# A change to a kernel

A Trainium2 kernel in raw Bass. Each change is traced through the code before it is run; then its result is given, and at the end why.

## The inputs

From the reference program:

~~~python
D_MODEL = 1024
BATCH = 1
SEQ = 1024
DEPTH = 1
CHUNK = 64
POOL_WINDOWS = (2, 4, 8, 16)
POOL_GROUP = 64
D_POOL = POOL_GROUP * len(POOL_WINDOWS)
N_HEADS = 8
HEAD_DIM = 64
D_ATTN = N_HEADS * HEAD_DIM
N_PREV_CHUNKS = 8
BAND = (N_PREV_CHUNKS + 1) * CHUNK
REL_CLIP = 128
N_REL = 2 * REL_CLIP + 1
D_CONV = 256
CONV_WIDTH = 31
D_FF = 4 * D_MODEL
N_BRANCH = 3
IN_SIZES = (D_POOL, D_ATTN, D_ATTN, D_ATTN, 2 * D_CONV, N_BRANCH * D_MODEL)
IN_SPLITS = tuple(int(v) for v in np.cumsum(IN_SIZES)[:-1])
D_IN = int(sum(IN_SIZES))
ALPHA = (2.0 * DEPTH) ** 0.25
BETA = (8.0 * DEPTH) ** -0.25
LN_EPS = 1e-5
NEG_INF = -1e30
kernel_name = "hybrid_chunk_causal_pool_attn_conv_block"
_drawn_inputs = setup_inputs
def setup_inputs(seed: int = 0) -> dict:
    key = jax.random.key(seed)
    ks = jax.random.split(key, 26)
    L, D = DEPTH, D_MODEL
    def nrm(k, shape, scale):
        return jax.random.normal(k, shape, jnp.float32) * scale
    return {
        'x': nrm(ks[0], (BATCH, SEQ, D), 1.0),
        'c': nrm(ks[1], (BATCH, D), 1.0),
        'w_ada': nrm(ks[2], (L, D, 6 * D), 0.5 * D ** -0.5),
        'b_ada': nrm(ks[3], (L, 6 * D), 0.02),
        'w_in': nrm(ks[4], (L, D, D_IN), D ** -0.5),
        'b_gate': nrm(ks[5], (L, N_BRANCH * D), 0.1),
        'w_pool': nrm(ks[6], (L, len(POOL_WINDOWS), POOL_GROUP, POOL_GROUP), POOL_GROUP ** -0.5),
        'pool_scale': 1.0 + nrm(ks[7], (L, D_POOL), 0.1),
        'rel_bias': nrm(ks[8], (L, N_HEADS, N_REL), 0.1),
        'conv_w': nrm(ks[9], (L, CONV_WIDTH, D_CONV), CONV_WIDTH ** -0.5),
        'conv_b': nrm(ks[10], (L, D_CONV), 0.02),
        'conv_ln_g': 1.0 + nrm(ks[11], (L, D_CONV), 0.05),
        'conv_ln_b': nrm(ks[12], (L, D_CONV), 0.02),
        'w_br_pool': nrm(ks[13], (L, D_POOL, D), BETA * D_POOL ** -0.5),
        'w_br_attn': nrm(ks[14], (L, D_ATTN, D), BETA * D_ATTN ** -0.5),
        'w_br_conv': nrm(ks[15], (L, D_CONV, D), BETA * D_CONV ** -0.5),
        'w_o': nrm(ks[16], (L, D, D), BETA * D ** -0.5),
        'ln_mix_g': 1.0 + nrm(ks[17], (L, D), 0.05),
        'ln_mix_b': nrm(ks[18], (L, D), 0.02),
        'w_ff1': nrm(ks[19], (L, D, D_FF), D ** -0.5),
        'b_ff1': nrm(ks[20], (L, D_FF), 0.02),
        'w_ff2': nrm(ks[21], (L, D_FF, D), BETA * D_FF ** -0.5),
        'b_ff2': nrm(ks[22], (L, D), 0.02),
        'ln_ff_g': 1.0 + nrm(ks[23], (L, D), 0.05),
        'ln_ff_b': nrm(ks[24], (L, D), 0.02),
    }
def setup_inputs(seed=0):
    import zlib
    import numpy as np
    out = dict(_drawn_inputs(seed))
    spreads = {}
    factors = {'b_ada': 3.627,
     'b_gate': 8.0,
     'pool_scale': 8.0,
     'rel_bias': 31.624,
     'conv_b': 8.0,
     'conv_ln_g': 34.385,
     'conv_ln_b': 64.0,
     'w_br_attn': 3.407,
     'ln_mix_b': 2.924,
     'b_ff1': 8.0,
     'b_ff2': 8.0,
     'ln_ff_b': 2.849}
    for name, (base, spread) in spreads.items():
        noise = np.random.default_rng([zlib.crc32(name.encode()), seed]).standard_normal(out[name].shape)
        drawn = base * np.exp(spread * noise) if base else spread * noise
        out[name] = __import__('jax').numpy.asarray(drawn.astype(out[name].dtype))
    for name, factor in factors.items():
        out[name] = (out[name] * factor).astype(out[name].dtype)
    return out
~~~

## The kernel

This version passes the check below. Parts that the changes do not touch are left out, as marked.

~~~python
import concourse.bass as bass
from concourse import mybir
from contextlib import ExitStack
SEQ = 1024
D = 1024
P = 128
KT = D // P
ST = SEQ // P
HALF = 512
D_POOL, D_ATTN, D_CONV = 256, 512, 256
CHUNK, N_PREV = 64, 8
HEADS, HEAD_DIM = 8, 64
# ... lines 13 to 16 left out
D_FF = 4 * D
# ... lines 18 to 26 left out
C_GATE = C_CONV + 2 * D_CONV
R_ADA, R_GATE, R_FF1 = 0, 48, 72
R_CONVB, R_CLNG, R_CLNB, R_PSC = 104, 106, 108, 110
ROWS_A, ROWS_C = 112, 2 * TAPS
N_P1 = 6
N_GATE0 = N_P1 + 3 * PAIRS
N_FF0 = N_GATE0 + 4 * KT
PLAIN = 4
FF_BLOCKS = D_FF // P
FF_PAIRS = FF_BLOCKS // 2
FIRST_PAIR = PLAIN // 2
PRODUCTS = 7
RAWS = 4
SLOTS = 8
# ... lines 41 to 46 left out
def trunk_layer(nc, x, c, w_ada, b_ada, w_in, b_gate, w_pool, pool_scale, rel_bias, conv_w, conv_b,
# ... lines 48 to 51 left out
    KB = 1024
    base = (nc.sbuf_base + 63) // 64 * 64
    top = nc.sbuf_usable_end
    def at(name, shape, dt, offset):
        size = 4
        for n in shape[1:]:
            size *= n
        assert base + offset + size <= top, (name, base + offset + size - top)
        return nc.alloc_sbuf_tensor_at(name, shape, dt, offset=base + offset)
    act_hi = at("act_hi", [P, KT, SEQ], f32r, 0)
    act_lo = at("act_lo", [P, KT, SEQ], f32r, 32 * KB)
    mid = at("mid", [P, KT, SEQ], f32, 64 * KB)
    w_raw = [at(f"w_raw{i}", [P, KT, P], f32, (96 + 4 * i) * KB) for i in range(2)]
    w_hi = [at(f"w_hi{i}", [P, KT, P], f32r, (104 + 4 * i) * KB) for i in range(2)]
    w_lo = [at(f"w_lo{i}", [P, KT, P], f32r, (112 + 4 * i) * KB) for i in range(2)]
    X = 120 * KB
# ... lines 68 to 85 left out
    h_pad = at("h_pad", [P, 2, PAD + SEQ], f32, X + 83 * KB + 512)
    z_pool = mid[:, 0:2, :]
    w_pool_bd = at("w_pool_bd", [P, 2, P], f32, X + 92 * KB)
    sq = at("sq", [P, 2, SEQ], f32, X + 64 * KB)
    conv_sig = [at(f"conv_sig{i}", [P, SEQ], f32, X + (72 + 4 * i) * KB) for i in range(2)]
    conv_std = conv_sig[1]
    br_hi = at("br_hi", [P, KT, SEQ], f32r, X)
    br_lo = at("br_lo", [P, KT, SEQ], f32r, X + 32 * KB)
# ... lines 94 to 99 stand in the diff
    tmp = [at(f"tmp{i}", [P, D], f32, X + (84 + 4 * i) * KB) for i in range(2)]
    mix_tmp = [at(f"mix_tmp{i}", [P, D], f32, (96 + 4 * i) * KB) for i in range(2)]
    gate_mix = at("gate_mix", [P, D], f32, X + 92 * KB)
# ... lines 103 to 109 stand in the diff
    set_hi = [at(f"set_hi{i}", [P, PRODUCTS, KT // 2, P], f32r, (64 + 28 * i) * KB) for i in range(2)]
    set_lo = [at(f"set_lo{i}", [P, PRODUCTS, KT // 2, P], f32r, (78 + 28 * i) * KB) for i in range(2)]
    pair_raw = [at(f"pair_raw{i}", [P, KT, 2 * P], f32, X + (80 - 8 * i) * KB) for i in range(2)]
    s_raw = at("s_raw", [P, 4, KT // 2, P], f32, X + 64 * KB)
    p1_copy, u2, u3, u4 = (at(n, [P, HALF], f32, X + (48 + 2 * i) * KB)
                           for i, n in enumerate(("p1_copy", "u2", "u3", "u4")))
    h_buf = [at(f"h_buf{i}", [P, 2, SEQ], f32, X + (88 - 32 * i) * KB) for i in range(2)]
    def slot_at(j):
        return (64 + 12 * j) * KB if j < 2 else ((j - 2) * 12 * KB if j < 7 else X)
    w2_hi = [at(f"w2_hi{j}", [P, D], f32r, slot_at(j)) for j in range(SLOTS)]
# ... lines 120 to 138 left out
    cols = little("cols", [P, ROWS_A + ROWS_C])
# ... lines 140 to 148 left out
    bn = little("bn", [P, 12])
    mean_var = little("mean_var", [P, ST, 2])
    rstd = little("rstd", [P, ST])
# ... lines 152 to 157 stand in the diff
    out_rows = out[0].rearrange("(t p) d -> t p d", p=P)
    ada_view = w_ada[0].rearrange("(p k) n -> p k n", k=8)
    win_view = w_in[0].rearrange("(k p) n -> p k n", p=P)
    resid_rows = resid_dram.rearrange("(t p) d -> t p d", p=P)
    wff1_view = w_ff1[0].rearrange("(k p) n -> p k n", p=P)
# ... lines 163 to 165 left out
    def win_col(n):
# ... lines 167 to 170 left out
        pair, part = divmod(n - N_P1, 3)
# ... lines 172 to 174 left out
    with ExitStack() as ctx:
        ps = ctx.enter_context(nc.psum_tensor("ps", [P, 8, HALF], f32))
        def sem(name):
            return ctx.enter_context(nc.semaphore(name))
        def banks(b, n=2):
            return ps[:, b:b + n, :].rearrange("p b n -> p (b n)")
        def f(ap):
            return ap.bitcast(f32)
# ... lines 183 to 185 left out
        w_arrived = [sem(f"w_arrived{i}") for i in range(2)]
        pool_w_in, rel_in, rel_stored = sem("pool_w_in"), sem("rel_in"), sem("rel_stored")
        bias_in = [sem(f"bias_in{i}") for i in range(2)]
        row_in = [sem(f"row_in{i}") for i in range(2)]
# ... lines 190 to 198 left out
        w_hi_done, w_lo_done = sem("w_hi_done"), sem("w_lo_done")
        row_hi_done, row_lo_done = sem("row_hi_done"), sem("row_lo_done")
# ... lines 201 to 220 left out
        centred1, x2_end_done = sem("centred1"), sem("x2_end_done")
        mg_hi_done, mg_lo_done = sem("mg_hi_done"), sem("mg_lo_done")
        mix_done, mix_free, res_done, x1_done = sem("mix_done"), sem("mix_free"), sem("res_done"), sem("x1_done")
        x2t_done, x2_tmp_done, x2_hi_done, x2_lo_done = (
            sem("x2t_done"), sem("x2_tmp_done"), sem("x2_hi_done"), sem("x2_lo_done"))
        ff2b_scaled, x1_scaled, mix_scaled, y_scaled = (
            sem("ff2b_scaled"), sem("x1_scaled"), sem("mix_scaled"), sem("y_scaled"))
# ... lines 228 to 235 stand in the diff
        pair_relu, pair_sq = sem("pair_relu"), sem("pair_sq")
        k_in = [sem(f"k_in{i}") for i in range(RAWS)]
# ... lines 238 to 244 left out
        def block_used(n):
            if n < N_P1:
                return z_done, 8 + n + 1
            pair, part = divmod(n - N_P1, 3)
            return h_done, 6 * pair + 2 * part + 2
        W0_GATES = 16 * N_GATE0 // 2
        LAST = KT - 1
        N_LAST = N_GATE0 + 4 * LAST
        W0_LAST = [W0_GATES + 32 * LAST, W0_GATES + 64 * LAST]
# ... lines 254 to 259 stand in the diff
            return 3 * (p - FIRST_PAIR + 1)
        def prods_before(p):
            return PRODUCTS * (p - FIRST_PAIR)
        def posts_before(p):
            return PRODUCTS * (p - FIRST_PAIR)
        def h_before(p):
            return 2 * (p - FIRST_PAIR)
# ... lines 267 to 289 left out
        def _(sp):
            def load_block(n):
                if n >= 2:
                    sp.wait_ge(w_lo_done, n - 1)
                c0 = win_col(n)
                sp.dma_start(w_raw[n % 2][:, :, :], win_view[:, :, c0:c0 + P]).then_inc(w_arrived[n % 2], 16)
# ... lines 296 to 356 left out
            def load_branches(slot, col):
                for k0, k1, view in ((0, 2, brp_view), (2, 6, bra_view), (6, 8, brc_view)):
                    sp.dma_start(w_raw[slot][:, k0:k1, :], view[:, :, bass.ds(col, P)]).then_inc(w_arrived[slot], 16)
            sp.wait_ge(w_lo_done, N_GATE0 + 2)
            load_branches((N_GATE0 + 3) % 2, 0)
            with sp.Fori(2, KT) as j_next:
                j = j_next - 1
                first = [sp.snap(j * P + (C_GATE + b * D)) for b in range(3)]
                cut = [sp.snap(j * 4 + (N_GATE0 + b - 1)) for b in range(4)]
                for b in range(4):
                    sp.wait_ge(w_lo_done, cut[b])
                    slot = (N_GATE0 + b) % 2
                    if b < 3:
                        sp.dma_start(w_raw[slot][:, :, :], win_view[:, :, bass.ds(first[b], P)])\
                            .then_inc(w_arrived[slot], 16)
# ... lines 372 to 377 left out
            def load_row(q, src):
                sp.dma_start(row_raw[q % 2][:, :], src).then_inc(row_in[q % 2], 16)
# ... lines 380 to 382 left out
            sp.wait_ge(w_lo_done, N_LAST - 1)
            load_branches(0, LAST * P)
            for b in range(3):
                c0 = C_GATE + b * D + LAST * P
                sp.wait_ge(w_lo_done, N_LAST + b)
                sp.dma_start(w_raw[(b + 1) % 2][:, :, :], win_view[:, :, c0:c0 + P]).then_inc(w_arrived[(b + 1) % 2], 16)
            for q in range(2, KT):
                if q in (4, 7):
                    n = 0 if q == 4 else 1
                    sp.wait_ge(w_lo_done, N_FF0 + n - 1)
# ... lines 393 to 398 stand in the diff
            for i in range(ST):
                sp.wait_ge(mg_lo_done, i + 1)
# ... lines 401 to 403 left out
            def load_pair(p):
                if p < FIRST_PAIR + 2:
                    if p == FIRST_PAIR:
# ... lines 407 to 413 stand in the diff
                    .then_inc(pair_in[p % 2], 16)
            def store_plain(n):
                sp.wait_ge(sq_done, n + 1)
                sp.dma_start(h_dram[n * P:(n + 1) * P, :], h_buf[0][:, n % 2, :]).then_inc(plain_stored[n % 2], 16)
            def store_pair(p):
                for i in range(2):
                    sp.wait_ge(pair_sq, h_before(p) + 1 + i)
                    sp.dma_start(h_dram[(2 * p + i) * P:(2 * p + i + 1) * P, :], h_buf[p % 2][:, i, :])\
                        .then_inc(h_stored[p % 2], 16)
            def load_k(q):
# ... lines 424 to 440 stand in the diff
            load_pair(FIRST_PAIR + 1)
            store_plain(2)
            store_plain(3)
            for p in range(FIRST_PAIR, FF_PAIRS):
                if p + 2 < FF_PAIRS:
                    load_pair(p + 2)
                if p == FF_PAIRS - 1:
                    sp.wait_ge(set_lo_done, sets_ready(p))
                    for n in range(2):
                        sp.wait_ge(plain_stored[n], 16 * PLAIN // 2)
# ... lines 451 to 463 stand in the diff
                sp.dma_start(out_rows[t], y_tmp[t % 2][:, :]).then_inc(stored[t % 2], 16)
            for q in range(FF_BLOCKS + SLOTS, 2 * FF_BLOCKS):
                load_k(q)
# ... lines 467 to 469 left out
            for h in range(2):
                cs = slice(h * HALF, (h + 1) * HALF)
# ... lines 472 to 483 left out
        def ff_arrived(n):
            return W0_FF[n % 2] + 16 * (n // 2 + 1)
# ... lines 486 to 488 left out
        def _(pool):
# ... lines 490 to 514 left out
            def window_mean(c, half, total):
                rows = slice(64 * half, 64 * half + 64)
                first = total[rows, 0:16]
# ... lines 518 to 560 left out
            pool.wait_ge(ln_in, 32)
            for t in range(ST + 1):
                if t < ST - 1:
# ... lines 564 to 576 stand in the diff
                    nc.gpsimd.tensor_tensor(row, row, ff2_bias[:, :], ALU.add).then_inc(res_done, 1)
                    pool.wait_ge(res_done, t)
            for t in range(ST - 1):
                pool.wait_ge(y_scaled, t + 1)
                tile = y_tmp[t % 2][:, :]
                nc.gpsimd.tensor_tensor(tile, tile, ln_b2[:, :], ALU.add).then_inc(y_ready, 1)
# ... lines 583 to 598 left out
        def _(act):
            def copy(out, in_, **kw):
                return nc.scalar.activation(out, in_, ACT.Copy, **kw)
            def cut_hi(n):
                act.wait_ge(w_arrived[n % 2], arrived(n))
                if n >= 2:
                    act.wait_ge(*block_used(n - 2))
                copy(w_hi[n % 2][:, :, :], w_raw[n % 2][:, :, :]).then_inc(w_hi_done, 1)
# ... lines 607 to 642 left out
            def take_half(pair, r):
                hz = 6 * pair + r
                part, half = divmod(r, 2)
# ... lines 646 to 683 left out
            for a in range(N_STEPS + 2):
                pair, i = divmod(a, STEPS)
                if a < N_STEPS:
                    col, cs = a % (2 * STEPS), prob_cols(i)
                    act.wait_ge(biased, a + 1)
                    nc.scalar.activation(probs[a % 2][:, cs], probs[a % 2][:, cs], ACT.Exp,
                                         bias=neg_max[:, col:col + 1], scale=-1.0,
# ... lines 691 to 712 left out
                if pool_mix_unit(a) is not None:
                    t, half = divmod(pool_mix_unit(a), 2)
# ... lines 715 to 732 left out
            for t in range(2):
                act.wait_ge(cnormed, 2 if t == 1 else 1)
                nc.scalar.activation(conv_sig[t][:, :], mid[:, 6 + t, :], ACT.Sigmoid,
                                     bias=cols[:, R_CLNB + t:R_CLNB + t + 1],
# ... lines 737 to 740 left out
            def gate_sigmoid(j, b, src):
                nc.scalar.activation(gate[b][:, :], src, ACT.Sigmoid,
                                     bias=cols[:, bass.ds(j + (R_GATE + 8 * b), 1)]).then_inc(sig_done, 1)
# ... lines 744 to 754 left out
            def gate_half_step(j, b):
                act.wait_ge(g_done, j * 3 + (b + 1 - EARLY))
                if b == 0:
                    act.wait_ge(w_lo_done, j * 4 + (N_GATE0 + 2))
                gate_sigmoid(j, b, banks(2 * (b % 2)))
            def cut_hi_into(slot, count):
                act.wait_ge(w_arrived[slot], count)
                copy(w_hi[slot][:, :, :], w_raw[slot][:, :, :]).then_inc(w_hi_done, 1)
# ... lines 763 to 776 left out
            def cut_row_hi(k):
                act.wait_ge(row_in[k % 2], 16 * (k // 2 + 1))
                copy(br_hi[:, k, :], row_raw[k % 2][:, :]).then_inc(row_hi_done, 1)
            def cut_merged_hi(k):
                act.wait_ge(merged_step, 3 * (k + 1))
                copy(act_hi[:, k, :], mid[:, k, :]).then_inc(mg_hi_done, 1)
            act.wait_ge(y_done, 3 * KT)
            act.wait_ge(merged_step, 3 * LAST)
            copy(tmp[1][:, :], banks(2)).then_inc(y2_saved, 1)
# ... lines 786 to 793 left out
            cut_hi_into(0, ff_arrived(0))
# ... lines 795 to 798 left out
            gate_sigmoid(LAST, 2, banks(0))
            for k in range(1, KT):
                cut_merged_hi(k)
            cut_hi_into(1, ff_arrived(1))
# ... lines 803 to 808 stand in the diff
            def modulate(q, k_end):
                act.wait_ge(x2t_done, q + 1)
                for k in range(k_end):
                    ins = nc.scalar.activation(tmp[q % 2][:, k * P:(k + 1) * P],
                                               banks(4 + 2 * (q % 2))[:, k * P:(k + 1) * P], ACT.Identity,
                                               bias=mod[:, 24 + k:25 + k], scale=mod[:, 32 + k:33 + k])
                ins.then_inc(x2_tmp_done, 1)
            def cut_x2_hi(q):
                act.wait_ge(x2_tmp_done, q + 1)
# ... lines 818 to 823 stand in the diff
                norm(first_norm(t), t, mix_tmp[t % 2][:, :])
                if t >= 1:
# ... lines 826 to 841 left out
            act.wait_ge(x2_end_done, 1)
            cut_x2_hi(ST - 1)
            scale_residual(ST - 1)
            def finish_plain(n):
                act.wait_ge(f1_done, n + 1)
# ... lines 847 to 857 stand in the diff
                act.wait_ge(t_added, i)
                copy(out, raw[:, :, :]).then_inc(t_hi_done, 1)
            def cut_set_hi(p):
                s = p % 2
                act.wait_ge(pair_in[s], 16 * ((p - FIRST_PAIR) // 2 + 1))
                if p == FIRST_PAIR:
                    act.wait_ge(spilled, 16 * ST)
                elif p == FIRST_PAIR + 1:
                    act.wait_ge(f1_done, PLAIN)
                    act.wait_ge(w_lo_done, N_FF0 + PLAIN)
                else:
                    act.wait_ge(prod_done, prods_before(p - 1))
                copy(set_hi[s][:, 0:2, :, :].rearrange("p i k n -> p (i k) n"), pair_raw[s][:, :, 0:P])\
                    .then_inc(set_hi_done, 1)
                copy(set_hi[s][:, 2, :, :], pair_raw[s][:, KT // 2:, P:2 * P]).then_inc(set_hi_done, 1)
            def cut_sums_hi(p):
                act.wait_ge(s_added, 4 * (p - FIRST_PAIR + 1))
                copy(set_hi[p % 2][:, 3:7, :, :], s_raw[:, :, :, :]).then_inc(set_hi_done, 1)
# ... lines 876 to 882 stand in the diff
            def finish_h(p, i):
                row, n = h_buf[p % 2][:, i, :], 2 * p + i
                act.wait_ge(post_done, posts_before(p) + 6 + i)
                nc.scalar.activation(row, row, ACT.Relu,
                                     bias=cols[:, R_FF1 + n:R_FF1 + n + 1]).then_inc(pair_relu, 1)
                act.wait_ge(pair_relu, h_before(p) + i + 1)
                nc.scalar.activation(row, row, ACT.Square).then_inc(pair_sq, 1)
            def cut_k_hi(q):
                s, rs = q % SLOTS, q % RAWS
                act.wait_ge(k_in[rs], 32 * (q // RAWS + 1))
                if q < SLOTS:
                    act.wait_ge(prod_done, prods_before(FF_PAIRS - 1 if q < 2 else FF_PAIRS))
                else:
                    act.wait_ge(k_used, q - SLOTS + 1)
# ... lines 897 to 914 stand in the diff
                save_first(p)
                if p + 1 < FF_PAIRS:
                    cut_sums_hi(p + 1)
# ... lines 918 to 921 left out
                if p + 1 == FF_PAIRS:
# ... lines 923 to 940 left out
        def _(dve):
# ... lines 942 to 946 left out
            def cut_lo(n):
                dve.wait_ge(w_hi_done, n + 1)
                nc.vector.tensor_tensor(w_lo[n % 2][:, :, :], w_raw[n % 2][:, :, :], f(w_hi[n % 2][:, :, :]),
                                        ALU.subtract).then_inc(w_lo_done, 1)
# ... lines 951 to 985 left out
            def gate_chunk(i):
                dve.wait_ge(reduced, i + 1)
                dve.wait_ge(ada_bias_in, 32)
                half = slice(i % 2 * HALF, i % 2 * HALF + HALF)
# ... lines 990 to 1025 left out
            def take_half_lo(pair, r):
                part, half = divmod(r, 2)
# ... lines 1028 to 1069 left out
            for a in range(N_STEPS + 1):
                pair, i = divmod(a, STEPS)
                if a < N_STEPS:
# ... lines 1073 to 1078 left out
                    bias = bias_rev[pair % 2][:, 0:width_of(i)][:, ::-1]
# ... lines 1080 to 1164 left out
            def cut_row_lo(k):
                dve.wait_ge(row_hi_done, k + 1)
                nc.vector.tensor_tensor(br_lo[:, k, :], row_raw[k % 2][:, :], f(br_hi[:, k, :]), ALU.subtract)\
                    .then_inc(row_lo_done, 1)
# ... lines 1169 to 1184 left out
            nc.vector.tensor_tensor(tmp[1][:, :], tmp[1][:, :], gate[2][:, :], ALU.mult).then_inc(y_used, 1)
# ... lines 1186 to 1189 left out
            def cut_x2(t):
                dve.wait_ge(x2_hi_done, t + 1)
                nc.vector.tensor_tensor(act_lo[:, :, t * P:(t + 1) * P],
                                        tmp[t % 2][:, :].rearrange("p (k s) -> p k s", s=P),
                                        f(act_hi[:, :, t * P:(t + 1) * P]), ALU.subtract).then_inc(x2_lo_done, 1)
# ... lines 1195 to 1197 left out
            def take_mix(t):
                dve.wait_ge(mix_done, t + 1)
                if t >= 2:
                    dve.wait_ge(x1_done, t - 1)
                nc.vector.tensor_tensor(mix_tmp[t % 2][:, :], banks(2 * (t % 2)), gate_mix[:, :], ALU.mult)\
                    .then_inc(mix_free, 1)
            def add_residual(t):
                row = mid[:, t, :]
                dve.wait_ge(mix_free, t + 1)
                dve.wait_ge(x_in[t], 32)
                link(nc.vector.scalar_tensor_tensor(out=row, in0=row, scalar=ALPHA, in1=mix_tmp[t % 2][:, :],
                                                    op0=ALU.mult, op1=ALU.add))
                stats(row, t)
            def second_stats(t):
                dve.wait_ge(x1_done, t + 1)
                stats(mid[:, t, :], t)
            for t in range(ST - 1):
                scratch = mix_tmp[t % 2][:, :]
                take_mix(t)
# ... lines 1217 to 1222 stand in the diff
                if t >= 1:
                    scale_bias(second_norm(t - 1), t - 1)
# ... lines 1225 to 1227 left out
            row = mid[:, t, :]
# ... lines 1229 to 1234 left out
            nc.vector.scalar_tensor_tensor(out=row, in0=row, scalar=mean_var[:, t, 0:1], in1=ln_g[:, :],
                                           op0=ALU.subtract, op1=ALU.mult).then_inc(centred1, 1)
# ... lines 1237 to 1239 left out
            nc.vector.scalar_tensor_tensor(out=row, in0=row, scalar=rstd[:, t:t + 1], in1=ln_b[:, :],
                                           op0=ALU.mult, op1=ALU.add).then_inc(x1_done, 1)
# ... lines 1242 to 1249 left out
            for k in range(KT // 2, KT):
                ins = nc.vector.tensor_scalar(tmp[t % 2][:, k * P:(k + 1) * P],
                                              banks(4 + 2 * (t % 2))[:, k * P:(k + 1) * P],
                                              mod[:, 32 + k:33 + k], mod[:, 24 + k:25 + k], ALU.mult, ALU.add)
# ... lines 1254 to 1279 stand in the diff
            def add_sums(p):
                s, n, lo, hi = p % 2, 4 * (p - FIRST_PAIR), slice(0, KT // 2), slice(KT // 2, KT)
                raw = pair_raw[s]
# ... lines 1283 to 1289 stand in the diff
                nc.vector.tensor_tensor(s_raw[:, 2], a11, a21, ALU.subtract).then_inc(s_added, 1)
                dve.wait_ge(s_added, n + 1)
                nc.vector.tensor_tensor(s_raw[:, 1], s_raw[:, 0], a11, ALU.subtract).then_inc(s_added, 1)
                dve.wait_ge(s_added, n + 3)
                nc.vector.tensor_tensor(s_raw[:, 3], a12, s_raw[:, 1], ALU.subtract).then_inc(s_added, 1)
            def cut_set_lo(p):
                s, n = p % 2, sets_ready(p - 1)
                dve.wait_ge(set_hi_done, n + 1)
                nc.vector.tensor_tensor(set_lo[s][:, 0:2, :, :].rearrange("p i k n -> p (i k) n"),
                                        pair_raw[s][:, :, 0:P],
                                        f(set_hi[s][:, 0:2, :, :]).rearrange("p i k n -> p (i k) n"),
                                        ALU.subtract).then_inc(set_lo_done, 1)
                dve.wait_ge(set_hi_done, n + 2)
                nc.vector.tensor_tensor(set_lo[s][:, 2, :, :], pair_raw[s][:, KT // 2:, P:2 * P],
                                        f(set_hi[s][:, 2, :, :]), ALU.subtract).then_inc(set_lo_done, 1)
            def cut_sums_lo(p):
                s = p % 2
                dve.wait_ge(set_hi_done, sets_ready(p))
                dve.wait_ge(s_added, 4 * (p - FIRST_PAIR + 1))
                nc.vector.tensor_tensor(set_lo[s][:, 3:7, :, :], s_raw[:, :, :, :], f(set_hi[s][:, 3:7, :, :]),
                                        ALU.subtract).then_inc(set_lo_done, 1)
            def post(p, i):
# ... lines 1312 to 1316 left out
                if i == 0:
                    dve.wait_ge(p1_saved, p - FIRST_PAIR + 1)
                elif i == 3:
                    if p < FIRST_PAIR + 2:
                        for m in range(2):
                            dve.wait_ge(plain_stored[m], 16 * PLAIN // 2)
                    else:
                        dve.wait_ge(h_stored[p % 2], 32 * ((p - FIRST_PAIR) // 2))
                dve.wait_ge(post_done, n + i)
                nc.vector.tensor_tensor(out, ps[:, prod_bank(p, prod), :], other[:, :], ALU.add).then_inc(post_done, 1)
            def scale_k(q):
                rs = q % RAWS
                dve.wait_ge(k_in[rs], 32 * (q // RAWS + 1))
                nc.vector.tensor_tensor(w2_raw[rs][:, :], w2_raw[rs][:, :], gate_ff[:, :], ALU.mult)\
                    .then_inc(w2_scaled, 1)
            def cut_k_lo(q):
                s, rs = q % SLOTS, q % RAWS
                dve.wait_ge(k_hi_done, 2 * q + 1)
                nc.vector.tensor_tensor(h_lo[s][:, :], h_raw[rs][:, :], f(h_hi[s][:, :]), ALU.subtract)
                dve.wait_ge(k_hi_done, 2 * q + 2)
# ... lines 1337 to 1349 stand in the diff
                else:
                    scale_k(0)
                    scale_k(1)
                post(p, 0)
                if p + 1 < FF_PAIRS:
                    cut_set_lo(p + 1)
                post(p, 1)
                if p + 1 < FF_PAIRS:
# ... lines 1358 to 1367 left out
            def take_tile(t):
                if t == 3:
                    dve.wait_ge(k_used, FF_BLOCKS)
# ... lines 1371 to 1381 left out
            def last_tile():
                t = ST - 1
                row, tile = resid[:, t, :], y_tmp[t % 2]
# ... lines 1385 to 1430 left out
        def _(pe):
            def product(out, parts, first, last):
                (sh, sl), (mh, ml) = parts
                nc.tensor.matmul(out, sh, mh, start=first, stop=False)
                nc.tensor.matmul(out, sh, ml, start=False, stop=False)
                return nc.tensor.matmul(out, sl, mh, start=False, stop=last)
            def act_part(k, cs):
                return act_hi[:, k, cs], act_lo[:, k, cs]
            def w_part(n, k):
                return w_hi[n % 2][:, k, :], w_lo[n % 2][:, k, :]
            def half_cols(h):
                return slice(h * HALF, (h + 1) * HALF)
# ... lines 1443 to 1450 left out
            def reduce_chunk(i):
# ... lines 1452 to 1459 left out
                else:
                    bank, first = (6, 0) if i < 4 else (7, 6)
# ... lines 1462 to 1509 left out
            def project(pair, m):
                part, r = divmod(m, 48)
                half, kk = divmod(r, 24)
# ... lines 1513 to 1542 left out
            def scores(a):
                pair, i = divmod(a, STEPS)
                s, width = pair % 2, width_of(i)
# ... lines 1546 to 1558 left out
                for part in range(parts):
                    ks = slice(first_key + part * n, first_key + (part + 1) * n)
# ... lines 1561 to 1673 left out
            pe.wait_ge(w_lo_done, N_LAST + 1)
# ... lines 1675 to 1682 left out
            for b in range(3):
                pe.wait_ge(w_lo_done, N_LAST + b + 2)
# ... lines 1685 to 1693 left out
            def transpose_x2(t):
                pe.wait_ge(normed, second_norm(t) + 1)
                if t >= 2:
                    pe.wait_ge(x2_tmp_done, t - 1)
                for k in range(KT):
                    ins = nc.tensor.transpose(banks(4 + 2 * (t % 2))[:, k * P:(k + 1) * P],
                                              tmp[t % 2][:, k * P:(k + 1) * P], ident[:, :])
                ins.then_inc(x2t_done, 1)
            for tiles in ((1, 0),) + tuple((t,) for t in range(2, ST)):
                if tiles[0] >= 2:
                    pe.wait_ge(mix_free, tiles[0] - 1)
                if tiles[0] == 2:
                    pe.wait_ge(y_used, 3 * KT)
                for k in range(KT):
                    if tiles[0] == 1:
                        pe.wait_ge(mg_lo_done, k + 1)
                        pe.wait_ge(row_lo_done, k + 1)
                    for t in sorted(tiles) if k == KT - 1 else tiles:
                        if k == 0 and t < 2:
                            pe.wait_ge(sig_done, 3 * KT - t)
                        for h in range(2):
                            cs = half_cols(h)
                            ins = product(ps[:, 2 * (t % 2) + h, :],
                                          (act_part(k, slice(t * P, (t + 1) * P)), (br_hi[:, k, cs], br_lo[:, k, cs])),
                                          k == 0, k == KT - 1)
                        if k == KT - 1:
# ... lines 1720 to 1760 stand in the diff
                before += FIRST_PAIR
                if old == 0:
                    pe.wait_ge(p1_saved, before - FIRST_PAIR + 1)
                else:
                    pe.wait_ge(post_done, posts_before(before) + (1, 4, 3, 5, 6, 7)[old - 1])
            def winograd(p):
                s = p % 2
                pe.wait_ge(set_lo_done, sets_ready(p))
                for i, (stat, hi, lo) in enumerate((
                        (0, act_hi[:, lower, early], act_lo[:, lower, early]), (4, t_hi[1], t_lo[1]),
# ... lines 1771 to 1778 stand in the diff
                                                                  (hi[:, k, :], lo[:, k, :])), k == 0, k == KT // 2 - 1)
                    ins.then_inc(prod_done, 1)
            for p in range(FIRST_PAIR, FF_PAIRS):
                winograd(p)
            def ff2(q, t, h):
                k, s, tok, cs = q % FF_BLOCKS, q % SLOTS, slice(t % 4 * P, (t % 4 + 1) * P), half_cols(h)
                return product(ps[:, tile_bank(t) + h, :],
                               ((h_hi[s][:, tok], h_lo[s][:, tok]), (w2_hi[s][:, cs], w2_lo[s][:, cs])),
                               k == 0, k == FF_BLOCKS - 1)
            GATHER = 4
            def free_tile(t):
                if t < 4:
                    pe.wait_ge(p1_saved, FF_PAIRS - FIRST_PAIR)
                    pe.wait_ge(post_done, posts_before(FF_PAIRS - 1) + (0, 4, 5, 7)[t])
                else:
                    pe.wait_ge(acc_done, t - 3)
            for part in range(2):
# ... lines 1796 to 1813 left out
                pe.wait_ge(k_lo_done, q0 + FF_BLOCKS)
# ... lines 1815 to 1850 left out
~~~

## The check

Each version is built for the chip and then run in the instruction-level simulator with its race detector on. The run must end, and the outputs must be finite and agree with the reference within bounds. A version can fail by a data race, a semaphore race, a deadlock, NaN or inf, wrong values, a read of memory that it has not written, or a refusal by the build. The simulator fills memory that was never written with NaN and refuses most reads of bytes that still belong to an earlier tile.

## Change 1, to the kernel above

~~~diff
--- before.py
+++ after.py
@@ -94,6 +94,9 @@
     gate_z = [at(f"gate_z{i}", [P, SEQ], f32, X + (92 + 4 * i) * KB) for i in range(2)]
     gate = [at(f"gate{i}", [P, SEQ], f32, X + (72 + 4 * i) * KB) for i in range(3)]
     row_raw = [at(f"row_raw{i}", [P, D], f32, X + (64 + 4 * i) * KB) for i in range(2)]
+    plain_raw = row_raw[0]
+    plain_hi = at("plain_hi", [P, KT, P], f32r, X + 68 * KB)
+    plain_lo = at("plain_lo", [P, KT, P], f32r, X + 64 * KB)
     ln_g = at("ln_g", [P, D], f32, X + 72 * KB)
     ln_b = at("ln_b", [P, D], f32, X + 76 * KB)
     ff2_bias = at("ff2_bias", [P, D], f32, X + 80 * KB)
@@ -103,7 +106,7 @@
     gate_ff = at("gate_ff", [P, D], f32, X + 96 * KB)
     t1_raw = at("t1_raw", [P, KT // 2, HALF], f32, X + 48 * KB)
     t4_raw = at("t4_raw", [P, KT // 2, HALF], f32, X + 56 * KB)
-    t3_raw = at("t3_raw", [P, KT // 2, HALF], f32, X + 64 * KB)
+    t3_raw = at("t3_raw", [P, KT // 2, HALF], f32, X + 32 * KB)
     t2_raw = at("t2_raw", [P, KT // 2, HALF], f32, X + 72 * KB)
     t_hi = [None] + [at(f"t{i + 2}_hi", [P, KT // 2, HALF], f32r, X + 16 * i * KB) for i in range(3)]
     t_lo = [None] + [at(f"t{i + 2}_lo", [P, KT // 2, HALF], f32r, X + (16 * i + 8) * KB) for i in range(3)]
@@ -152,6 +155,7 @@
     neg_mean = little("neg_mean", [P, ST])
     rel_dram = nc.dram_tensor("rel_scratch", (HEADS, 768), f32, kind="Internal").ap()
     h_dram = nc.dram_tensor("h_scratch", (D_FF, SEQ), f32, kind="Internal").ap()
+    u2_dram = nc.dram_tensor("u2_scratch", (P, KT, SEQ), f32, kind="Internal").ap()
     resid_dram = nc.dram_tensor("resid_scratch", (SEQ, D), f32, kind="Internal").ap()
     gate_dram = nc.dram_tensor("gate_scratch", (2, D), f32, kind="Internal").ap()
     x_rows = x[0].rearrange("(t p) d -> t p d", p=P)
@@ -228,8 +232,8 @@
         f1_done, relu_done, sq_done = sem("f1_done"), sem("relu_done"), sem("sq_done")
         spilled, plain_stored, h_stored = sem("spilled"), [sem(f"plain_stored{i}") for i in range(2)], \
             [sem(f"h_stored{i}") for i in range(2)]
-        u_joined, t_added, t_hi_done, t_lo_done = (
-            sem("u_joined"), sem("t_added"), sem("t_hi_done"), sem("t_lo_done"))
+        u_stored, u_in, t_added, t_hi_done, t_lo_done = (
+            [sem(f"u_stored{i}") for i in range(2)], sem("u_in"), sem("t_added"), sem("t_hi_done"), sem("t_lo_done"))
         pair_in = [sem(f"pair_in{i}") for i in range(2)]
         s_added, set_hi_done, set_lo_done = sem("s_added"), sem("set_hi_done"), sem("set_lo_done")
         prod_done, p1_saved, post_done = sem("prod_done"), sem("p1_saved"), sem("post_done")
@@ -254,6 +258,8 @@
         W0_FF = [W0_LAST[0] + 64, W0_LAST[1] + 32]
         def tile_bank(t):
             return (6, 0, 2, 4)[t % 4]
+        def plain_bank(n, h):
+            return ((0, 4), (2, 5), (1, 3), (6, 7))[n][h]
         def prod_bank(p, i):
             return (prods_before(p) + i + 4) % 8
         def sets_ready(p):
@@ -393,6 +399,8 @@
                     sp.dma_start(w_raw[n][:, :, :], wff1_view[:, :, n * P:(n + 1) * P]).then_inc(w_arrived[n], 16)
                 sp.wait_ge(row_lo_done, q - 1)
                 load_row(q, w_o[0, q * P:(q + 1) * P, :])
+            sp.wait_ge(row_lo_done, KT)
+            sp.dma_start(plain_raw[:, :], wff1_view[:, :, 2 * P:3 * P]).then_inc(row_in[0], 16)
             sp.wait_ge(y_used, 3 * KT)
             sp.dma_start(ln_g[:, :], ln_mix_g[0:1, :].partition_broadcast(P)).then_inc(ln_in, 16)
             sp.dma_start(ln_b[:, :], ln_mix_b[0:1, :].partition_broadcast(P)).then_inc(ln_in, 16)
@@ -407,7 +415,8 @@
                         sp.wait_ge(res_done, ST)
                         sp.wait_ge(x2_lo_done, ST - 1)
                     else:
-                        sp.wait_ge(t_lo_done, 2)
+                        sp.wait_ge(t_added, 4)
+                        sp.wait_ge(t_lo_done, 1)
                 else:
                     sp.wait_ge(set_lo_done, sets_ready(p - 2))
                 sp.dma_start(pair_raw[p % 2][:, :, :], wff1_view[:, :, 2 * p * P:2 * (p + 1) * P])\
@@ -424,17 +433,38 @@
                 k, cs = q % FF_BLOCKS, slice(q // FF_BLOCKS * HALF, (q // FF_BLOCKS + 1) * HALF)
                 if q >= RAWS:
                     sp.wait_ge(k_lo_done, q - RAWS + 1)
-                if q == PLAIN:
-                    for i in range(2):
-                        sp.wait_ge(h_stored[i], 32 * (FF_PAIRS - FIRST_PAIR) // 2)
+                if PLAIN <= q < FF_BLOCKS:
+                    sp.wait_ge(h_stored[k // 2 % 2], 32 * ((k // 2 - FIRST_PAIR) // 2 + 1))
                 sp.dma_start(w2_raw[q % RAWS][:, :], w_ff2[0, k * P:(k + 1) * P, :]).then_inc(k_in[q % RAWS], 16)
                 sp.dma_start(h_raw[q % RAWS][:, :], h_dram[k * P:(k + 1) * P, cs]).then_inc(k_in[q % RAWS], 16)
-            for t in range(ST):
+            def spill(t):
                 sp.wait_ge(res_done, t + 1)
                 sp.dma_start(resid_rows[t], mid[:, t, :]).then_inc(spilled, 16)
-            for n in range(2, PLAIN):
-                sp.wait_ge(w_lo_done, N_FF0 + n - 1)
-                sp.dma_start(w_raw[n % 2][:, :, :], wff1_view[:, :, n * P:(n + 1) * P]).then_inc(w_arrived[n % 2], 16)
+            def load_u(out, half, cs):
+                ks = slice(half * KT // 2, (half + 1) * KT // 2)
+                sp.dma_start(out[:, :, :], u2_dram[:, ks, cs]).then_inc(u_in, 16)
+            for q in range(ST):
+                sp.wait_ge(x2_tmp_done, q + 1)
+                if q == ST - 1:
+                    sp.wait_ge(x2_end_done, 1)
+                sp.dma_start(u2_dram[:, :, q * P:(q + 1) * P], tmp[q % 2][:, :].rearrange("p (k s) -> p k s", s=P))\
+                    .then_inc(u_stored[q % 2], 16)
+                if q >= 1:
+                    spill(q - 1)
+                if q == 5:
+                    sp.wait_ge(mix_done, ST)
+                    for i in range(2):
+                        sp.wait_ge(u_stored[i], 16 * ST // 4)
+                    load_u(t1_raw, 0, slice(0, HALF))
+                    load_u(t4_raw, 1, slice(0, HALF))
+                elif q == 6:
+                    sp.wait_ge(x1_done, ST)
+                    sp.dma_start(w_raw[1][:, :, :], wff1_view[:, :, 3 * P:4 * P]).then_inc(w_arrived[1], 16)
+            for i in range(2):
+                sp.wait_ge(u_stored[i], 16 * ST // 2)
+            load_u(t3_raw, 0, slice(HALF, SEQ))
+            load_u(t2_raw, 1, slice(HALF, SEQ))
+            spill(ST - 1)
             load_pair(FIRST_PAIR)
             store_plain(0)
             store_plain(1)
@@ -451,13 +481,15 @@
                     for q in range(RAWS):
                         load_k(q)
                 store_pair(p)
+            for q in range(RAWS, 2 * SLOTS):
+                load_k(q)
             sp.wait_ge(prod_done, prods_before(FF_PAIRS))
             sp.wait_ge(spilled, 16 * ST)
             for t in range(ST):
                 sp.dma_start(resid[:, t, :], resid_rows[t]).then_inc(resid_in, 16)
             sp.dma_start(ln_g2[:, :], ln_ff_g[0:1, :].partition_broadcast(P)).then_inc(ln_in, 16)
             sp.dma_start(ln_b2[:, :], ln_ff_b[0:1, :].partition_broadcast(P)).then_inc(ln_in, 16)
-            for q in range(RAWS, FF_BLOCKS + SLOTS):
+            for q in range(2 * SLOTS, FF_BLOCKS + SLOTS):
                 load_k(q)
             for t in range(ST // 2):
                 sp.wait_ge(y_ready, t + 1)
@@ -564,13 +596,6 @@
                     pool.wait_ge(mix_scaled, t + 1)
                     nc.gpsimd.tensor_tensor(mid[:, t, :], mix_tmp[t % 2][:, :], ln_b[:, :], ALU.add).then_inc(x1_done, 1)
                     pool.wait_ge(x1_done, t + 1)
-                if t == ST:
-                    pool.wait_ge(mix_done, ST)
-                    pool.wait_ge(x2_lo_done, ST // 2)
-                    for i, u in enumerate((t1_raw, t4_raw)):
-                        ks = slice(i * KT // 2, (i + 1) * KT // 2)
-                        nc.gpsimd.tensor_tensor(u[:, :, :], f(act_hi[:, ks, 0:HALF]), f(act_lo[:, ks, 0:HALF]), ALU.add)\
-                            .then_inc(u_joined, 1)
                 if t >= 1:
                     pool.wait_ge(x1_scaled, t)
                     row = mid[:, t - 1, :]
@@ -803,6 +828,7 @@
             def second_ln(q):
                 if q >= 2:
                     act.wait_ge(x2_lo_done, q - 1)
+                    act.wait_ge(u_stored[q % 2], 16 * (q // 2))
                 norm(second_norm(q), q, tmp[q % 2][:, :])
             def scale_residual(q):
                 copy(mid[:, q, :], mid[:, q, :], scale=ALPHA).then_inc(x1_scaled, 1)
@@ -818,6 +844,10 @@
                 copy(act_hi[:, :, q * P:(q + 1) * P], tmp[q % 2][:, :].rearrange("p (k s) -> p k s", s=P))\
                     .then_inc(x2_hi_done, 1)
             for t in range(ST - 1):
+                if t == 1:
+                    act.wait_ge(row_in[0], 16 * (KT // 2 + 1))
+                    act.wait_ge(row_lo_done, KT)
+                    copy(plain_hi[:, :, :], plain_raw[:, :].rearrange("p (k n) -> p k n", n=P)).then_inc(w_hi_done, 1)
                 take_root(first_norm(t), t)
                 if t >= 1:
                     take_root(second_norm(t - 1), t - 1)
@@ -847,11 +877,14 @@
                 if n == 0:
                     act.wait_ge(x2_lo_done, ST)
                     act.wait_ge(mix_free, ST)
+                    act.wait_ge(u_stored[1], 16 * ST // 2)
                 if n >= 2:
                     act.wait_ge(plain_stored[n % 2], 16 * (n // 2))
                 row = h_buf[0][:, n % 2, :]
-                nc.scalar.activation(row, banks(2 * (n % 2)), ACT.Relu,
-                                     bias=cols[:, R_FF1 + n:R_FF1 + n + 1]).then_inc(relu_done, 1)
+                for h in range(2):
+                    ins = nc.scalar.activation(row[:, h * HALF:(h + 1) * HALF], ps[:, plain_bank(n, h), :], ACT.Relu,
+                                               bias=cols[:, R_FF1 + n:R_FF1 + n + 1])
+                ins.then_inc(relu_done, 1)
                 act.wait_ge(relu_done, n + 1)
                 nc.scalar.activation(row, row, ACT.Square).then_inc(sq_done, 1)
             def cut_t_hi(i, out, raw):
@@ -876,7 +909,7 @@
             def save_first(p):
                 act.wait_ge(prod_done, prods_before(p) + 1)
                 if p == FIRST_PAIR:
-                    act.wait_ge(t_lo_done, 4)
+                    act.wait_ge(t_lo_done, 2)
                 else:
                     act.wait_ge(post_done, posts_before(p - 1) + 5)
                 copy(p1_copy[:, :], ps[:, prod_bank(p, 0), :]).then_inc(p1_saved, 1)
@@ -897,18 +930,20 @@
                 copy(h_hi[s][:, :], h_raw[rs][:, :]).then_inc(k_hi_done, 1)
                 act.wait_ge(w2_scaled, q + 1)
                 copy(w2_hi[s][:, :], w2_raw[rs][:, :]).then_inc(k_hi_done, 1)
-            for n in range(2):
-                finish_plain(n)
-                cut_hi_into(n, ff_arrived(n + 2))
-            cut_t_hi(2, t_hi[2][:, :, :], t3_raw)
+            act.wait_ge(f1_done, 2)
+            cut_hi_into(1, ff_arrived(3))
+            finish_plain(0)
+            finish_plain(1)
+            cut_set_hi(FIRST_PAIR)
             cut_t_hi(3, t_hi[1][:, :, :], t2_raw)
-            cut_set_hi(FIRST_PAIR)
+            cut_sums_hi(FIRST_PAIR)
             finish_plain(2)
-            cut_sums_hi(FIRST_PAIR)
-            cut_t_hi(4, t_hi[3][:, :, :], t4_raw)
             act.wait_ge(f1_done, PLAIN)
             cut_t_hi(1, act_hi[:, 0:KT // 2, HALF:], t1_raw)
+            cut_t_hi(2, t_hi[2][:, :, :], t3_raw)
             finish_plain(3)
+            act.wait_ge(t_lo_done, 3)
+            cut_t_hi(4, t_hi[3][:, :, :], t4_raw)
             for p in range(FIRST_PAIR, FF_PAIRS):
                 if p + 1 < FF_PAIRS:
                     cut_set_hi(p + 1)
@@ -1217,6 +1252,10 @@
                 add_residual(t)
                 if t >= 1:
                     second_stats(t - 1)
+                if t == 2:
+                    dve.wait_ge(w_hi_done, N_FF0 + 3)
+                    nc.vector.tensor_tensor(plain_lo[:, :, :], plain_raw[:, :].rearrange("p (k n) -> p k n", n=P),
+                                            f(plain_hi[:, :, :]), ALU.subtract).then_inc(w_lo_done, 1)
                 if t >= 3:
                     cut_x2(t - 3)
                 scale_bias(first_norm(t), t)
@@ -1254,26 +1293,17 @@
             ins.then_inc(x2_end_done, 1)
             dve.wait_ge(x2_end_done, 1)
             cut_x2(t)
-            def cut_plain_lo(n):
-                dve.wait_ge(w_hi_done, N_FF0 + n + 1)
-                nc.vector.tensor_tensor(w_lo[n % 2][:, :, :], w_raw[n % 2][:, :, :], f(w_hi[n % 2][:, :, :]),
-                                        ALU.subtract).then_inc(w_lo_done, 1)
-            late = slice(HALF, SEQ)
-            for i, u in enumerate((t3_raw, t2_raw)):
-                ks = slice(i * KT // 2, (i + 1) * KT // 2)
-                if i == 0:
-                    dve.wait_ge(x2_lo_done, ST)
-                else:
-                    dve.wait_ge(x1_done, ST)
-                nc.vector.tensor_tensor(u[:, :, :], f(act_hi[:, ks, late]), f(act_lo[:, ks, late]), ALU.add)\
-                    .then_inc(u_joined, 1)
-            dve.wait_ge(u_joined, 4)
-            for i, (out, a, b) in enumerate(((t1_raw, t3_raw, t1_raw), (t3_raw, t2_raw, t3_raw),
-                                             (t2_raw, t2_raw, t1_raw), (t4_raw, t4_raw, t2_raw))):
+            dve.wait_ge(w_hi_done, N_FF0 + PLAIN)
+            nc.vector.tensor_tensor(w_lo[1][:, :, :], w_raw[1][:, :, :], f(w_hi[1][:, :, :]), ALU.subtract)\
+                .then_inc(w_lo_done, 1)
+            def add_t(i):
+                out, a, b = ((t1_raw, t3_raw, t1_raw), (t3_raw, t2_raw, t3_raw), (t2_raw, t2_raw, t1_raw),
+                             (t4_raw, t4_raw, t2_raw))[i]
+                dve.wait_ge(t_added, i)
                 nc.vector.tensor_tensor(out[:, :, :], a[:, :, :], b[:, :, :], ALU.subtract).then_inc(t_added, 1)
-                dve.wait_ge(t_added, i + 1)
-                if i in (1, 2):
-                    cut_plain_lo(i + 1)
+            dve.wait_ge(u_in, 64)
+            for i in range(3):
+                add_t(i)
             def cut_t_lo(i, out, raw, hi):
                 dve.wait_ge(t_hi_done, i)
                 nc.vector.tensor_tensor(out, raw[:, :, :], f(hi), ALU.subtract).then_inc(t_lo_done, 1)
@@ -1283,7 +1313,7 @@
                 a11, a12, a21, a22 = raw[:, lo, 0:P], raw[:, hi, 0:P], raw[:, lo, P:2 * P], raw[:, hi, P:2 * P]
                 dve.wait_ge(pair_in[s], 16 * ((p - FIRST_PAIR) // 2 + 1))
                 if p == FIRST_PAIR:
-                    dve.wait_ge(t_lo_done, 1)
+                    dve.wait_ge(f1_done, PLAIN - 1)
                 else:
                     dve.wait_ge(set_lo_done, sets_ready(p - 1))
                 nc.vector.tensor_tensor(s_raw[:, 0], a21, a22, ALU.add).then_inc(s_added, 1)
@@ -1337,13 +1367,14 @@
                 dve.wait_ge(w2_scaled, q + 1)
                 nc.vector.tensor_tensor(w2_lo[s][:, :], w2_raw[rs][:, :], f(w2_hi[s][:, :]), ALU.subtract)\
                     .then_inc(k_lo_done, 1)
-            cut_t_lo(1, t_lo[2][:, :, :], t3_raw, t_hi[2][:, :, :])
-            cut_t_lo(2, t_lo[1][:, :, :], t2_raw, t_hi[1][:, :, :])
             add_sums(FIRST_PAIR)
             cut_set_lo(FIRST_PAIR)
             cut_sums_lo(FIRST_PAIR)
-            cut_t_lo(3, t_lo[3][:, :, :], t4_raw, t_hi[3][:, :, :])
-            cut_t_lo(4, act_lo[:, 0:KT // 2, HALF:], t1_raw, act_hi[:, 0:KT // 2, HALF:])
+            cut_t_lo(1, t_lo[1][:, :, :], t2_raw, t_hi[1][:, :, :])
+            cut_t_lo(2, act_lo[:, 0:KT // 2, HALF:], t1_raw, act_hi[:, 0:KT // 2, HALF:])
+            cut_t_lo(3, t_lo[2][:, :, :], t3_raw, t_hi[2][:, :, :])
+            add_t(3)
+            cut_t_lo(4, t_lo[3][:, :, :], t4_raw, t_hi[3][:, :, :])
             for p in range(FIRST_PAIR, FF_PAIRS):
                 if p + 1 < FF_PAIRS:
                     add_sums(p + 1)
@@ -1720,41 +1751,38 @@
                             ins.then_inc(mix_done, 1)
                 if tiles[0] >= 2:
                     transpose_x2(tiles[0] - 2)
-            def ff1_half(t, h):
+            def plain_cols(n, h, first, width):
                 for k in range(KT):
-                    ins = product(ps[:, 2 * (t % 2) + h, :], (w_part(t, k), act_part(k, half_cols(h))),
+                    part = (plain_hi[:, k, :], plain_lo[:, k, :]) if n == 2 else w_part(n, k)
+                    ins = product(ps[:, plain_bank(n, h), first:first + width],
+                                  (part, act_part(k, slice(h * HALF + first, h * HALF + first + width))),
                                   k == 0, k == KT - 1)
                 return ins
-            def ff1_quarter(t, q):
-                cs = slice(q * HALF // 2, (q + 1) * HALF // 2)
-                for k in range(KT):
-                    ins = product(banks(2 * (t % 2))[:, cs], (w_part(t, k), act_part(k, cs)), k == 0, k == KT - 1)
-                return ins
             pe.wait_ge(x2_lo_done, ST // 2)
-            for t in range(2):
-                pe.wait_ge(w_lo_done, N_FF0 + t + 1)
-                pe.wait_ge(mix_free, ST - 1 + t)
-                ff1_half(t, 0)
-                transpose_x2(ST - 2 + t)
+            for n in range(3):
+                pe.wait_ge(w_lo_done, N_FF0 + n + 1)
+                pe.wait_ge(mix_free, ST - 1 + n % 2)
+                plain_cols(n, 0, 0, HALF)
+                if n != 1:
+                    transpose_x2(ST - 2 + n // 2)
             for q in (2, 3):
                 pe.wait_ge(x2_lo_done, 2 * (q + 1))
-                for t in range(2):
-                    ins = ff1_quarter(t, q)
+                for n in range(2):
+                    ins = plain_cols(n, 1, (q - 2) * HALF // 2, HALF // 2)
                     if q == 3:
                         ins.then_inc(f1_done, 1)
-            for t in range(2, PLAIN):
-                pe.wait_ge(w_lo_done, N_FF0 + t + 1)
-                pe.wait_ge(relu_done, t - 1)
-                ff1_half(t, 0)
-                ff1_half(t, 1).then_inc(f1_done, 1)
+            plain_cols(2, 1, 0, HALF).then_inc(f1_done, 1)
+            pe.wait_ge(w_lo_done, N_FF0 + PLAIN)
+            for h in range(2):
+                ins = plain_cols(3, h, 0, HALF)
+            ins.then_inc(f1_done, 1)
             lower, upper = slice(0, KT // 2), slice(KT // 2, KT)
             early, late = slice(0, HALF), slice(HALF, SEQ)
             def bank_read(p, i):
                 if prods_before(p) + i < 8:
-                    if i == 0 and p == FIRST_PAIR:
-                        pe.wait_ge(x2_tmp_done, ST)
-                        pe.wait_ge(x2_end_done, 1)
-                    elif i == 4:
+                    if i < 2 and p == FIRST_PAIR:
+                        pe.wait_ge(relu_done, i + 1)
+                    elif i == 2:
                         pe.wait_ge(relu_done, PLAIN)
                     return
                 before, old = divmod(prods_before(p) + i - 8, PRODUCTS)
@@ -1771,8 +1799,8 @@
                         (3, act_hi[:, lower, late], act_lo[:, lower, late]), (5, t_hi[2], t_lo[2]),
                         (1, act_hi[:, upper, early], act_lo[:, upper, early]),
                         (6, act_hi[:, upper, late], act_lo[:, upper, late]), (2, t_hi[3], t_lo[3]))):
-                    if p == FIRST_PAIR and i in (1, 2):
-                        pe.wait_ge(t_lo_done, 2 * i)
+                    if p == FIRST_PAIR and i in (1, 2, 3, 6):
+                        pe.wait_ge(t_lo_done, min(i, 4))
                     bank_read(p, i)
                     for k in range(KT // 2):
                         ins = product(ps[:, prod_bank(p, i), :], ((set_hi[s][:, stat, k, :], set_lo[s][:, stat, k, :]),
~~~

### Trace

1. The diff, in order.
 - New names: plain_raw = row_raw[0] (X+64..68 KB), plain_hi X+68..72, plain_lo X+64..68. t3_raw moves from X+64 to X+32 (8 KB).
 - u2_dram is added. u_joined is replaced by u_stored[2] and u_in. plain_bank is added.
 - SP: load of block 2 into plain_raw (row_in[0]), pair-3 wait, load_k waits, spill and u2 stores/loads, block 3 into w_raw[1], load_k split.
 - Pool: joins removed.
 - ACT: second_ln wait, plain_hi cut at t == 1, finish_plain banks, save_first wait, new order.
 - DVE: plain_lo at t == 2, w_lo[1] cut, add_t, add_sums wait, new order.
 - PE: plain_cols, bank_read, t_lo_done waits.

2. Is plain_raw typed and shaped for its uses? row_raw[0] is [P, D] and receives `wff1_view[:, :, 2*P:3*P]`, shape [P, 8, 128], through `plain_raw[:, :]`, shape [P, 1024]. Both have 1024 elements per partition in the same order. The other DMAs that the diff adds match shapes: the diff's own `u2_dram` store rearranges tmp to [P, 8, 128], and the ACT and DVE reads rearrange plain_raw to (p k n). Of the DMAs that the diff adds, this is the one whose two sides differ in shape, [128, 1024] against [128, 8, 128]. Whether the builder compares shapes or element counts is not in the printed lines; the Trainium skill does not say. The byte order would be correct, so this remains a question about the builder and carries no verdict.

3. plain_lo lies at X+64, exactly over plain_raw. The DVE subtract has out = plain_lo and in0 = plain_raw, both in natural k,n order and contiguous 4-byte elements. It is an exact in-place elementwise operation by one instruction, so each element is read before its own write. It waits `w_hi_done, N_FF0 + 3`, so ACT's read of plain_raw is finished. tensor_tensor has no 2-port mode, so no half-way port writes ahead. Closed.

4. plain_hi at X+68 is row_raw[1]. Its last reader is cut_row_lo(7), and ACT waits `row_lo_done, KT`. row_raw[0]'s last reader is row 6, and SP waits the same count. row_in[0] holds 16*4 = 64 after rows 0, 2, 4, 6, so block 2 makes 80 = 16*(KT//2+1). The earlier increments are drained, because row_lo_done 8 implies they arrived. PE reads of rows use br_hi/br_lo, not row_raw. Closed.

5. Counts of w_hi_done and w_lo_done. Blocks 0 and 1 raise them to N_FF0+2, the new cut to N_FF0+3, block 3 to N_FF0+4. ACT cuts n=0, n=1, then t == 1, then block 3, in order. DVE waits N_FF0+3 at t == 2; its blocks 0 and 1 lo cuts sit in elided lines before the mix. Block 3 waits `N_FF0 + PLAIN`. The counts agree.

6. w_raw[1] reload versus mix_tmp: mix_tmp0 is 96..100 KB and mix_tmp1 100..104 KB, and w_raw[1] is 100..104 KB. Block 3 loads into mix_tmp[1] after `x1_done, ST`. The users of mix_tmp[1] end with t = 5 in the Pool add (x1_done 6); t = 7 on DVE works on mid in its tail after take_mix(7). Elided lines may touch mix_tmp[1] at t = 7, but centred1 and x1 use row, and add_residual reads mix_tmp[1] before stats and so before x1_done 8. Closed. w_arrived[1] reaches ff_arrived(3) = W0_FF[1]+32 with one load. w_hi[1] is overwritten only after `act.wait_ge(f1_done, 2)`: plain_cols for n = 1 ends there. w_lo[1] follows through w_hi_done.

7. Can SP stall before that? At q = 6 it waits x2_tmp_done 7, then res_done 6, then x1_done 8. x2_tmp_done 7 needs second_ln(6) with u_stored[0] >= 48, which q = 4's store gives. second_ln(7) needs u_stored[1] >= 48, from q = 5's store, issued before. res_done 6 needs x1_scaled 6 and, before it on Pool, mix_scaled 7. At q = 5, `mix_done, ST` needs all mix matmuls; take_mix(5) frees banks for t = 7, and PE's transpose_x2(5) precedes tile 7's successor. PE order is mix(7), then transpose_x2(5), so x2_tmp_done 6 already implies mix(7). No cycle.

8. u2 contents: x2_tmp_done(q) marks tmp complete, and q = 7 adds `x2_end_done, 1` for the DVE half. tmp overwrite by second_ln waits u_stored[q%2] >= 16*(q//2): q = 2 gives 16 from q = 0, so the store has landed. The wait cannot be mixed, since store q is issued only after second_ln(q). The early load at q = 5 waits 16*8//4 = 32 on each: stores 0,2 and 1,3 are the needed tokens 0..511. But store 4 and 5 are already issued on u_stored[0] and u_stored[1], so can 32 be met with part of store 4? Store 4 was issued after second_ln(4), which waited u_stored[0] >= 32 while only stores 0 and 2 were issued. Likewise store 5 follows second_ln(5) at >= 32. Thus data has landed, and SP learned it through x2_tmp_done. Is the threshold itself met by different increments? Stores 0 and 2 alone had brought 32 before store 4's issue, so it is fixed.

9. Targets: t1_raw X+48..56 and t4_raw X+56..64 are in br_lo (X+32..64); `mix_done, ST` ends those reads. t3_raw X+32..40 and t2_raw X+72..80 (ln_g, ln_b) come after u_stored both 64. Does that cover ln_g and ln_b? u_stored 7 needs second_ln(7), after x1_done 8, and ln_g/ln_b are read by x1 work before that. Pool's tile 6 add of ln_b precedes x1_done 7 and 8. Closed. h_raw/w2_raw, elided, do not enter here.

10. tmp[0]=X+84, tmp[1]=X+88. h_buf[0] is X+88..96 over tmp[1] and gate_mix. finish_plain(0) waits x2_lo_done ST, mix_free ST and u_stored[1] 64. pair_raw[0] is X+80..96 (p = 2 is even, 16 KB at KT*2P*4 = 8 KB): X+80..88, over ff2_bias and tmp[0]. load_pair(2) waits res_done 8, x2_lo_done 7, and SP itself waited u_stored[0] 64. Good. pair_raw[1] is X+72..80, over t2_raw: it needs t2_raw's readers finished, add_t(3) included, because `t4 = t4 - t2`.

11. load_pair(3) waits `t_added, 4` and `t_lo_done, 1`. The fourth add is add_t(3), issued by DVE after cut_t_lo(3). t_lo_done 1 is the t2 cut. Readers are all ended. SP's sequence is load_pair(2), store_plain(0), store_plain(1), load_pair(3), store_plain(2). finish_plain(2) needs plain_stored[0] 16 from store_plain(0), issued before. finish_plain(3) needs plain_stored[1] 16, also before. ACT's chain to add_t(3): cut_t_hi(2) waits t_added 2, and DVE cut_t_lo(3) follows; no need of pair 3. Closed.

12. t destination overlaps. t_hi[1] X..8, t_lo[1] X+8..16, t_hi[2] X+16, t_lo[2] X+24, t_hi[3] X+32..40, t_lo[3] X+40. t3_raw is X+32..40, so t_hi[3] must follow cut_t_lo(3): ACT waits `t_lo_done, 3`. Good. cut_t_hi(4) waits t_added 4. p1_copy, u2..u4 are X+48..56, over t1_raw: save_first waits `t_lo_done, 2`, the t1 cut. s_raw X+64..72 covers plain_hi/lo: add_sums waits f1_done 3, PE block 2 finished. s_raw is 4*4*128*4 = 8 KB. h_buf[1] is X+56..64, over t4_raw; finish_h(3) follows products needing t_lo_done 4 in winograd(2). post(2) writes u's only, and pair-3's h row comes after prod of pair 3. Closed.

13. act_hi late lower overwritten by cut_t_hi(1): waits f1_done PLAIN. The sets lie at 64..: set_hi[0] 64..78, set_lo[0] 78..92 over mid, with `spilled, 128`. Spilled is raised by SP's spill(7), issued before load_pair(2). set 1 starts at 92: mid's last row, behind ACT's same `spilled` wait, and w buffers, guarded by f1_done PLAIN.

14. ACT deadlock test: cut_set_hi(2), cut_t_hi(3) waits t_added 3, then cut_sums_hi(2) waits s_added 4. DVE add_sums(2) waits f1_done 3, PE block 2, independent of ACT's later work. finish_plain(0) needs f1_done 1. `act.wait_ge(f1_done, 2)` precedes the block 3 cut, and DVE's w_lo wait precedes add_t. PE continues to block 3. No cycle.

15. PSUM. n = 0: banks 0,4; n = 1: 2,5; n = 2: 1,3; n = 3: 6,7. Mix uses 0..3, transposes 4..7. Block 0 bank 0 waits mix_free 7; then transpose_x2(6) in banks 4,5. Block 1 bank 2 waits mix_free 8. Block 2 bank 1 waits count 7; transpose_x2(7) in 6,7. Bank 4,5 in the late half wait x2_lo_done 6, then 8; the read of banks 4,5 by modulate(6) ends before x2_lo_done 7. The first late quarter for q = 2 waits only `x2_lo_done, 6`. It writes bank 4 for n = 0, while transpose_x2(6) has filled banks 4,5 and ACT's modulate(6) reads them. What orders them? PE issued transpose_x2(7) earlier, which waits `normed, second_norm(7)+1` and `x2_tmp_done, 6`. normed for 7 comes from second_ln(7).

16. ACT's printed tail around second_ln(7) is elided, but second_ln(7) itself waits `x2_lo_done, 6`; normal loop order places modulate(6) either side of it. In the passing code transpose_x2(7) waited the same and ff1_quarter wrote banks 0..3 only, and Winograd bank 4 waited `x2_tmp_done, ST`. The new early use of bank 4 has no x2_tmp_done wait of count 7. If ACT runs modulate(6) before second_ln(7), normed gives the order by ACT's in-order queue and its semaphore; if after, bank 4 is overwritten. SP's store 6 does not feed PE either. Loads for second_ln(7) also depend on x1_done 8, produced by DVE's tail, so ACT would naturally do modulate(6) first; the deciding lines 826 to 841 are left out.

17. Banks 6,7 for n = 3: transpose 7 is read by ACT and DVE; block 2's late half follows x2_lo_done 8, which covers both. prod_bank(2,0) = 4 waits relu 1, 5 waits relu 2, i = 2 (bank 6) waits relu 4; bank 7, 0, 1, 2 follow. Closed. save_first and post waits by (1,4,3,5,6,7) are unchanged.

18. winograd(2) waits: i = 1 uses t[1], t_lo_done 1; i = 2 t_lo_done 2 for act late lower; i = 3 t[2], 3; i = 6 t[3], 4. These match DVE's order.

19. load_k for q = 4..15 now precedes resid: q = 4 needs pair 2, h_stored[0] 32; q = 6, pair 3, h_stored[1] 32. A later pair can lend increments: pair 4's stores also raise h_stored[0]. All stores are issued by then, so 32 can be met with pair 4's part while pair 2's is unlanded only if no wait intervened; post(p,3) waits h_stored[p%2] >= 32*((p-2)//2), before pair p's rows are written. That fixes each threshold.

20. Waits up to q = 15 need k_lo_done 12, with k_used 4 for slot reuse, since q - 8 + 1 reaches 4 at q = 11. PE's ff2 for the first four tiles needs free_tile and k_lo_done, not resid, apart from elided lines. resid loads precede q = 16 onward. No cycle appears.

21. Forecast: the ledger of counts and overlaps closes. The riskiest new access is PE's late-half write of banks 4 and 5 against modulate(6), ordered through transpose_x2(7)'s `normed` wait if ACT keeps modulate(6) before second_ln(7). The version is expected to pass, with a PSUM race as the main alternative.

Verdict before the run: it passes the check (chance of passing: 77 in 100).

### Result

The version passed the check. It also gave the right result on a Trainium2 chip.

## Why change 1 passed

A near version failed with a data race:

~~~text
RaceCondition: Single-core race (core 0)
WRITE(h_buf0_133) without proper synchronization with prior op READ(tmp1_107) that updates u_stored1 to 64, but this WRITE only waited on u_stored1 >= 48. The prior op is SDMA packets on HWDGE queue of SP (qSPDynamicHW) engines 0,1,2,3,4,5,6,7,8,9,10,11,12,13,14,15 (#154 on engine 0).
Prior Instruction I-444 :  SP DMACopy wait:S[x2_end_done]>=1 out=[dt.float32@u2_scratch_set+896:[[1024, 1024], [1, 1], [1, 128]]] in=[dt.float32@tmp1_107_set:[[1024, 128], [128, 8], [1, 128]]] queue=qSPDynamicHW mode=Copy oob_is_err=True cce_op=AluOpType.bypass single_packet=False ant_dge_precooked=False  update:S[u_stored1]+=16
[cut]
~~~

From that version to this one:

~~~diff
--- before.py
+++ after.py
@@ -878,4 +878,5 @@
                     act.wait_ge(x2_lo_done, ST)
                     act.wait_ge(mix_free, ST)
+                    act.wait_ge(u_stored[1], 16 * ST // 2)
                 if n >= 2:
                     act.wait_ge(plain_stored[n % 2], 16 * (n // 2))
~~~

The easiest place to break is the memory of `tmp[1]`, X+88 to X+92 KB, which lies inside `h_buf[0]`, X+88 to X+96 KB. The change makes SP copy `tmp[q % 2]` to `u2_dram`. The last copy, q = 7, reads `tmp[1]`, and `finish_plain(0)` then writes `h_buf[0]` on ACT.

The waits `x2_lo_done, ST` and `mix_free, ST` count only compute instructions. They say nothing about a DMA that is still reading. The line that does is `act.wait_ge(u_stored[1], 16 * ST // 2)`, which is 64: the four odd stores q = 1, 3, 5, 7 at 16 each. Without it, ACT's highest wait on that semaphore is the one in `second_ln(7)`, `16 * (q // 2)` = 48, which covers only stores 1, 3 and 5.

The near version lacks exactly this line. Its message names WRITE(h_buf0) against READ(tmp1), "updates u_stored1 to 64", "only waited on u_stored1 >= 48". The offset +896 is 7 × 128, so it is store 7.

The deciding rule, from the DMA skill page, is that only the full completion count shows that a DMA has finished. The overlap comes from the code and the missing order from the message.

The trace in hindsight. Step 10 decided it: it places `h_buf[0]` over `tmp[1]` and names the `u_stored[1]` wait of 64.
Step 6, "The users of mix_tmp[1] end with t = 5": `take_mix(7)` writes it and `add_residual(7)` reads it, before `x1_done` 8.
Step 10, "16 KB" and "X+80..96": `pair_raw[0]` is 8 KB, X+80 to X+88, as the same step then says.
Step 12, "post(2) writes u's only": `finish_h` applies Relu in place to `h_buf[p % 2]` after `post_done`, so posts fill `h_buf[0]` too.
Steps 5, 16 and 20 rested on left-out lines, and step 16 also guessed ACT's order. The pass settles for build and simulator the shape doubt of step 2 and the bank 4 doubt of steps 15 and 16; the chip run gave the right result.

To carry over. When a change adds a DMA that reads a scratch buffer, find every later writer of those bytes under any name, and check that each is ordered behind the last such DMA, not only behind the compute readers: here by a wait, of its own or through what another engine has waited for, for that DMA's full count.
